# A change to a kernel

A Trainium2 kernel in Tile. Each change is traced through the code before it is run; then its result is given, and at the end why.

## The inputs

From the reference program:

~~~python
D_MODEL = 1024
BATCH = 1
SEQ = 2048
DEPTH = 1
D_INNER = D_MODEL
HEAD_DIM = 64
N_HEADS = D_INNER // HEAD_DIM
N_MIXERS = 2
GRID_W = 64
NA_ROWS = 8
NA_COLS = 16
NA_QBLOCK = 16
NA_KBLOCK = NA_QBLOCK + NA_COLS
DIL_PAIRS = ((128, 1), (512, 4), (2048, 16))
N_DIL_GROUPS = len(DIL_PAIRS)
RMS_EPS = 1e-6
NEG_INF = -1e30
kernel_name = "hybrid_natten_dilated_encoder"
_drawn_inputs = setup_inputs
def setup_inputs(seed: int = 0) -> dict:
    key = jax.random.key(seed)
    ks = jax.random.split(key, 10)
    f32 = jnp.float32
    n_in_a = 4 * D_INNER
    n_in_b = (3 * N_DIL_GROUPS + 1) * D_INNER
    return {
        "x": jax.random.normal(ks[0], (BATCH, SEQ, D_MODEL), f32),
        "norm_0": 1.0 + 0.02 * jax.random.normal(ks[1], (D_MODEL,), f32),
        "w_in_0": jax.random.normal(ks[2], (D_MODEL, n_in_a), f32) * D_MODEL ** -0.5,
        "rpb_0": 0.02 * jax.random.normal(ks[3], (N_HEADS, 2 * NA_ROWS - 1, 2 * NA_COLS - 1), f32),
        "w_out_0": jax.random.normal(ks[4], (D_INNER, D_MODEL), f32) * D_INNER ** -0.5,
        "norm_1": 1.0 + 0.02 * jax.random.normal(ks[5], (D_MODEL,), f32),
        "w_in_1": jax.random.normal(ks[6], (D_MODEL, n_in_b), f32) * D_MODEL ** -0.5,
        "w_out_1": jax.random.normal(ks[7], (D_INNER, D_MODEL), f32) * D_INNER ** -0.5,
        "norm_f": 1.0 + 0.02 * jax.random.normal(ks[8], (D_MODEL,), f32),
    }
def setup_inputs(seed=0):
    import zlib
    import numpy as np
    out = dict(_drawn_inputs(seed))
    spreads = {}
    factors = {'norm_0': 8.0, 'rpb_0': 24.106, 'norm_f': 8.985}
    for name, (base, spread) in spreads.items():
        noise = np.random.default_rng([zlib.crc32(name.encode()), seed]).standard_normal(out[name].shape)
        drawn = base * np.exp(spread * noise) if base else spread * noise
        out[name] = __import__('jax').numpy.asarray(drawn.astype(out[name].dtype))
    for name, factor in factors.items():
        out[name] = (out[name] * factor).astype(out[name].dtype)
    return out
~~~

## The kernel

This version passes the check below. Parts that the changes do not touch are left out, as marked.

~~~python
from contextlib import ExitStack
from types import SimpleNamespace
import numpy as np
import concourse.bass as bass
import concourse.tile as tile
from concourse import mybir
from concourse._compat import with_exitstack
from concourse.masks import make_identity
F32 = mybir.dt.float32
F32R = mybir.dt.float32r
BF16 = mybir.dt.bfloat16
I32 = mybir.dt.int32
AF = mybir.ActivationFunctionType
OP = mybir.AluOpType
PSUM = bass.MemoryType.PSUM
DRAM = bass.MemoryType.DRAM
S, D, H, HD = 2048, 1024, 16, 64
ROWS, GW, KH, KW = 32, 64, 8, 16
NK = D // 128
NU = 4 * D // 256
NP = H // 2
EPS = 1e-6
ROOT = (0.703952253, 2.38924456)
ROOT_K = 2 * (2 * ROOT[0]) ** 2
# ... lines 25 to 31 stand in the diff
GROUPS = [(0, 7), (2, 1), (4, 3), (6, 5)]
FIRST = [0, 0, 1, 2, 3, 4, 5, 6]
WIDE = [2, 3, 3, 3]
BIAS = [(u1 - u0) * 80 for u0, u1 in TYPE_ROWS]
KINDS = {"q": 0, "k": 4, "v": 8, "g": 12}
def bias_tables(rpb):
    out = []
    for t, (u0, u1) in enumerate(TYPE_ROWS):
        T = (0, 1, 3)[t]
        got = []
        for G in (1, 0):
            qr, col, strip, kr, c = np.ogrid[T * 8:T * 8 + 8, :8, :WIDE[G], T * 8 + u0:T * 8 + u1, :8]
            half = []
            for g in GROUPS[G]:
                qc = g * 8 + col
                kc = (FIRST[g] + strip) * 8 + c
                rs = np.clip(qr - KH // 2, 0, ROWS - KH)
                cs = np.clip(qc - KW // 2, 0, GW - KW)
                ok = (kr >= rs) & (kr < rs + KH) & (kc >= cs) & (kc < cs + KW)
                b = rpb[:, np.clip(kr - qr + KH - 1, 0, 2 * KH - 2), np.clip(kc - qc + KW - 1, 0, 2 * KW - 2)]
                half.append(np.where(ok, b, np.float32(NEG)).reshape(NP, 2, 64, -1))
            got.append(np.concatenate(half, axis=2).transpose(0, 2, 1, 3).reshape(NP, 128, -1))
        out += got
    return np.concatenate(out, axis=2)
def linear():
    at, n = {}, 0
    for strips in [(0,), (1, 2), (3, 4), (5, 6), (7,)]:
        for s in range(2):
            for strip in strips:
                for g in range(max(strip - 1, 0), min(strip + 2, 8)):
                    at[s, strip, g] = n
                    n += 1
    return at
@with_exitstack
def build(ctx, tc, x, xr, xt, wg, bias, w_out, n0, nf, out):
    nc = tc.nc
    ctx.enter_context(tc.manual_schedule())
    dram = ctx.enter_context(tc.tile_pool(name="dram", bufs=1, space=DRAM))
    qd = [dram.tile([128, S], F32, name=f"qd{p}") for p in range(NP)]
    kd = [dram.tile([128, S], F32, name=f"kd{p}") for p in range(NP)]
    sgd = [dram.tile([128, S], F32, name=f"sgd{p}") for p in range(NP)]
    vd = [dram.tile([4, S, 128], F32, name=f"vd{u}") for u in range(2)]
    ogd = [dram.tile([128, 4, NP, 128], F32, name=f"ogd{T}") for T in range(4)]
    vsd = {f: dram.tile([4, 128, 512], F32, name=f"vsd{f}") for f in ("S1", "S4")}
    vsp = {f: dram.tile([4, 2, 128, 512], F32, name=f"vsp{f}") for f in ("S2", "S3")}
    vu1 = dram.tile([4, 128, 512], F32, name="vu1")
    wod = {f: dram.tile([128, 4, 2, 512], F32, name=f"wod{f}") for f in ("T1", "T2", "T3", "T4")}
    def pool(name, bufs):
        p = ctx.enter_context(tc.tile_pool(name=name, bufs=bufs))
        return lambda shape, dt, nm: p.tile(shape, dt, name=nm, tag=name)
    one = ctx.enter_context(tc.tile_pool(name="one", bufs=1))
    xs = pool("xs", 32)
    wp = pool("wp", 8)
    raw = pool("raw", 6)
    kp = pool("kp", 2)
    qp = pool("qp", 2)
    vp = pool("vp", 2)
    vhalf = []
    def vh(shape, dt, nm):
        if not vhalf:
            t = vp([128, 1024], dt, nm)
            vhalf.extend((t[:, :512], t[:, 512:]))
        return vhalf.pop(0)
    sp = pool("sp", 2)
    xp = pool("xp", 8)
    mkp = pool("mkp", 1)
    pt = pool("pt", 1)
    mp = pool("mp", 10)
    ep = pool("ep", 2)
    def sixths():
        t = pt([128, 3072], F32R, "sixths")
        return [t[:, i * 512:i * 512 + 512] for i in range(6)]
    lp = pool("lp", 1)
    ev = pool("ev", 8)
    rbp = pool("rbp", 3)
    tiny = ctx.enter_context(tc.tile_pool(name="tiny", bufs=6))
    banks = ctx.enter_context(tc.tile_pool(name="banks", bufs=8, space=PSUM))
    def bank(n, name):
        return banks.tile([128, n], F32, name=name, tag="bank")
    z = ev([128, 512], BF16, "z")
# ... lines 112 to 138 left out
    def load_item(it):
        kind, a, b = it
        t = raws[it] = raw([128, 512], F32, "raw")
# ... lines 142 to 191 left out
    def diagonal(c, home=ev, late=False):
# ... lines 193 to 203 left out
        if home is not ev:
# ... lines 205 to 298 left out
        assert all(k in written for k in keys), keys
# ... lines 300 to 304 left out
    def evac(kind, hp, c, p, then):
        tmp = ev([128, 512], F32, "tmp")
        nc.vector.tensor_tensor(lay(kind, tmp), of(kind, p), lay(kind, rb[c]), OP.mult)
        then.append(lambda: give(kind, hp, c, tmp))
    def give(kind, hp, c, t, bank_=False):
# ... lines 310 to 313 left out
        to, at = (lambda o: lay(kind, o), of(kind, t)) if bank_ else (lambda o: o, t)
        if kind == "g":
            sg = ev([128, 512], F32, "sg")
# ... lines 317 to 320 left out
        if bank_:
            t = ev([128, 512], F32, kind)
# ... lines 323 to 344 left out
    def evac_v(u, t, p):
        v = ev([128, 512], F32, "v")
# ... lines 347 to 354 left out
    def seven_products(us, c0, X1, also):
# ... lines 356 to 358 left out
        made, held = [0], []
        def load_w(n, f, home=raw):
            A[n, f] = home([128, 512], F32, "raw")
# ... lines 362 to 395 left out
        def out_(n, a, c, P, u, then):
            kind, j = us[n]
            tmp = ev([128, 512], F32, "tmp")
# ... lines 399 to 474 left out
    def load_v0(u, a, b, t=None, cols=slice(0, 512), by=nc.sync):
        key = u, a, b
        if key not in VR:
            VR[key] = t or raw([128, 512], F32, "raw")
# ... lines 479 to 502 left out
    def load_s(q, *js):
        for j in js:
# ... lines 505 to 511 left out
            VR[q, j] = t = raw([128, 512], F32, "raw")
# ... lines 513 to 528 left out
    def stage_one():
# ... lines 530 to 538 left out
        slots = {"T1": [(xs, 512)] * 8, "T2": [(mp, 512)] * 8, "T3": [(sp, 512)] * 2 + sixth,
                 "T4": [(mp, 512)] * 2 + [(qp, 512)] * 2 + [(vh, 512)] * 4}
# ... lines 541 to 574 left out
        def value_split(j, f):
            h, l = ev([128, 512], F32R, "vsh"), ev([128, 512], F32R, "vsl")
# ... lines 577 to 685 left out
        for t in range(4):
            u = ev([128, 512], F32, "u1v")
# ... lines 688 to 700 left out
        load_rows(1, range(4), ev)
# ... lines 702 to 753 left out
        load_rows(1, range(4, 8), ev)
# ... lines 755 to 764 left out
        on(16, diagonal, 1, ev, True)
        on(18, spread_rstd, 1)
        on(23, seven.scale_held)
        def ask_pair(a):
            spot = mkp([128, 3, 512], F32, "raw")
# ... lines 770 to 826 left out
        on(N - 6, diagonal, 2, ev, True)
# ... lines 828 to 832 left out
        on(N - 1, diagonal, 3, ev, True)
# ... lines 834 to 837 left out
        def give_v(u, t, p, add):
            v = ev([128, 512], F32, "v")
# ... lines 840 to 844 left out
        def late_value(P, i):
# ... lines 846 to 851 left out
            if P in (6, 7):
                U = U2 if P == 6 else U3
                U[i] = (ev if P == 6 else xp)([128, 512], F32, "u%d" % P)
# ... lines 855 to 887 left out
    def stage_two():
# ... lines 889 to 893 left out
        slots = {"T2": [(mp, 512)] * 8,
                 "T3": [(sp, 512)] * 2 + sixth[:5] + [(qp, 512)],
                 "T4": [(vh, 512)] * 4 + [(mp, 512)] * 2 + [sixth[5], (lp, 512)]}
# ... lines 897 to 915 left out
        def out_split(k, f):
            def g():
                o = OW[{"T1": "B11", "T3": "B12", "T2": "B22", "T4": "B21"}[f]]
                h, l = ev([128, 512], F32R, "oh"), ev([128, 512], F32R, "ol")
# ... lines 920 to 951 left out
        def give_v(u, t, ps, add):
            v = ev([128, 512], F32, "v")
# ... lines 954 to 957 left out
        def values_product(P, i):
# ... lines 959 to 969 left out
            elif P == 6:
                U2[i] = ev([128, 512], F32, "u2")
# ... lines 972 to 1050 left out
    def projections():
        for n, (kind, j, ph, c) in enumerate(halves):
            state["half"] = n
            w = (KINDS[kind] + j, ph)
            for a in range(2):
                if n == len(halves) - 5 and a == 0:
                    for k in range(RES_EARLY):
                        load_res(*turns_[k])
# ... lines 1059 to 1114 left out
    X, PT, ST = {}, {}, {}
    def score_places(cs, R):
        at = {"order": [(C, s) for C in cs for s in range(2)]}
# ... lines 1118 to 1125 left out
    def scores(i, between=None):
# ... lines 1127 to 1139 left out
        ST[i] = st = tiny.tile([128, 12], F32, name="st")
        for j, (C, pst) in enumerate(got):
            X[i, C] = [xp([128, 512], F32, f"x{s}")[:, :R * WIDE[C]] for s in range(2)]
            for s in range(2):
                o = 2 * j + s
                nc.vector.tensor_tensor_reduce(X[i, C][s], pst[s], EM[p, ROW_TYPE[T]][C > 0][s], -1.0, 1e38,
                                               OP.add, OP.min, st[:, o:o + 1])
            if between and j == 0:
                between()
            for s in range(2):
                o = 2 * j + s
                nc.scalar.activation(X[i, C][s], X[i, C][s], AF.Exp, bias=st[:, o:o + 1], scale=-1.0,
                                     accum_out=st[:, 4 + o:5 + o])
    def normalise(i, both=False, between=None):
        st = ST.pop(i)
        nc.vector.reciprocal(st[:, 8:12], st[:, 4:8])
        for j, C in enumerate(pairs[i][2]):
            for s in range(2):
                o = 8 + 2 * j + s
                if both and j:
                    nc.vector.tensor_scalar(X[i, C][s], X[i, C][s], st[:, o:o + 1], None, op0=OP.mult)
                else:
                    nc.gpsimd.tensor_scalar(X[i, C][s], X[i, C][s], st[:, o:o + 1], 1.0, op0=OP.mult, op1=OP.mult)
# ... lines 1163 to 1168 left out
        PT[m] = pt([128, 3072], F32, "pta")
        t = PT[m].rearrange("p (n h c) -> p h n c", h=2, c=64)
        ends = (6, 14, 22)
        size = (6, 8, 8)
        ph = {(b, h): bank(size[b] * 64, f"ph{h}") for b in range(3) for h in range(2)}
        left = {(b, h): size[b] for b in range(3) for h in range(2)}
        def copy(b, h):
            o, i_ = t[:k, h, ends[b] - size[b]:ends[b]], ph[b, h][:k].rearrange("p (n c) -> p n c", c=64)
            if h:
                nc.vector.tensor_copy(o, i_)
            else:
                nc.scalar.activation(o, i_, AF.Copy)
        group = {g: C for C in range(4) for g in GROUPS[C]}
        home = lambda n: sum(n // 2 >= e for e in ends)
        lists = [sorted((home(n), group[g] // 2, n, s, strip, g) for (s, strip, g), n in spots.items() if n % 2 == h) for h in range(2)]
        for two in zip(*lists):
            for h, (b, late_, n, s, strip, g) in enumerate(two):
                q = slice(64 * h, 64 * h + 64)
                o = (n // 2 - ends[b] + size[b]) * 64
                at = (strip - FIRST[g]) * k
                nc.tensor.transpose(ph[b, h][:k, o:o + 64], X[2 * m + late_, group[g]][s][q, at:at + k], ident[q, q])
                left[b, h] -= 1
            for b, h in sorted(left):
                if left[b, h] == 0:
                    left[b, h] = -1
                    copy(b, h)
    def values(m):
        p, T = order[m]
        k = 8 * (KEY_ROWS[T][1] - KEY_ROWS[T][0])
        o = bank(512, "o")
        vt = VT[p, T]
        t = PT[m]
        for C in range(4):
            X.pop((2 * m + C // 2, C))
        for strip in range(8):
            g0, g1 = max(strip - 1, 0), min(strip + 2, 8)
            for s in range(2):
                n = spots[s, strip, g0]
                nc.tensor.matmul(o[s * 64:s * 64 + 64, g0 * 64:g1 * 64], vt[:k, strip, s * 64:s * 64 + 64],
                                 t[:k, n * 64:(n + g1 - g0) * 64], start=strip == 0, stop=strip == 7, skip_group_check=True)
        del VT[p, T]
        og = ev([128, 512], F32, "og")
        nc.vector.tensor_tensor(og, o, SG.pop((p, T)), OP.mult)
        def keep():
            nc.sync.dma_start(ogd[T][:, :, slot(T, p)], og.rearrange("p (i q) -> p i q", i=4))
            written.add(("og", p, T))
            stored_at[p, T] = clock[0]
        store(("og", p, T), 4, keep)
    late = {}
    def late_loads():
        for j in range(2):
            nc.sync.dma_start(accs[j], bass.AP(tensor=nf.tensor, offset=nf.offset + 512 * j,
                                               ap=[[0, 128], [1, 512]]))
            store(("nf", j), 36, lambda j=j: nc.scalar.activation(accs[j], accs[j], AF.Copy, scale=float(D) ** 0.5 * NF_SCALE))
        late["nf"] = accs
    RES, G, Y = {}, {}, {}
    tiles = S // 128
    def og_ready(n):
        T = n // 4
        return all(("og", p, T) in written and clock[0] - stored_at[p, T] >= 12 for p in range(NP))
    def load_og(n):
        T, i = divmod(n, 4)
        must(*[("og", p, T) for p in range(NP)])
        G[n] = t = wp([128, NK, 128], F32, "ograw")
        nc.sync.dma_start(t, ogd[T][:, i])
    def load_res(n, j):
        RES[n, j] = rbp([128, 512], F32, "xr")
        nc.sync.dma_start(RES[n, j], x[n * 128:n * 128 + 128, 512 * j:512 * j + 512])
    def split_og(n):
        t = G[n]
        state["event"] = clock[0]
        h, l = wp([128, NK, 128], F32R, "gh"), wp([128, NK, 128], F32R, "gl")
        for j in range(2):
            s = slice(4 * j, 4 * j + 4)
            nc.scalar.activation(h[:, s], t[:, s], AF.Copy)
            nc.vector.tensor_tensor(l[:, s], t[:, s], h[:, s].bitcast(F32), OP.subtract)
        G[n] = [(h[:, i], l[:, i]) for i in range(NK)]
    squared = [0]
    def add_rows(n, j, ps):
        xr = RES.pop((n, j))
        state["event"] = clock[0]
        if n not in Y:
            Y[n] = [None, None], tiny.tile([128, 8], F32, name="st3")
        y, st = (raw if j and n < 3 else ev)([128, 512], F32, "y"), Y[n][1]
        Y[n][0][j] = y
        if n == tiles - 1:
            cut = [slice(0, 256), slice(256, 512)] if j else [slice(0, 512)]
            for s in cut:
                nc.vector.tensor_tensor(y[:, s], ps[:, s], xr[:, s], OP.add)
            for k, s in enumerate(cut):
                to = st[:, (j if k == 0 else 5):(j if k == 0 else 5) + 1]
                nc.scalar.activation(xr[:, s], y[:, s], AF.Square, scale=0.5 ** 0.5, accum_out=to)
            if j == 0:
                nc.vector.tensor_scalar(st[:, 6:7], st[:, 0:1], 0.5 * D * EPS, None, op0=OP.add)
                nc.scalar.activation(st[:, 7:8], st[:, 6:7], AF.Sqrt)
            else:
                nc.vector.tensor_scalar(st[:, 7:8], st[:, 1:2], st[:, 6:7], None, op0=OP.add)
            w = ev([128, 512], F32, "yw")
            nc.vector.scalar_tensor_tensor(w, y, 0.5 ** 0.5 / NF_SCALE, late["nf"][j], op0=OP.mult, op1=OP.mult)
            Y[n][0][j] = w
            squared[0] += 1
            return
        nc.vector.tensor_tensor(y, ps, xr, OP.add)
        def square():
            nc.scalar.activation(xr, y, AF.Square, scale=0.5 ** 0.5, accum_out=st[:, j:j + 1])
            squared[0] += 1
            if n == tiles - 2:
                w = Y[n][0][j] = ev([128, 512], F32, "yw")
                nc.vector.scalar_tensor_tensor(w, y, 0.5 ** 0.5 / NF_SCALE, late["nf"][j], op0=OP.mult, op1=OP.mult)
        store(("y", n, j), 5, square)
    def finish(n):
        y, st = Y[n]
        h, r, a = st[:, 2:3], st[:, 3:4], st[:, 4:5]
        def root():
            if n == tiles - 1:
                nc.scalar.activation(h, st[:, 5:6], AF.Sqrt, bias=st[:, 7:8], scale=1.0)
                nc.vector.reciprocal(r, h)
                return
            if n >= PLAIN:
                nc.vector.tensor_scalar(h, st[:, 0:1], st[:, 1:2], 0.5 * D * EPS, op0=OP.add, op1=OP.add)
                nc.scalar.activation(h, h, AF.Sqrt)
                nc.vector.reciprocal(r, h)
                if n < tiles - 2:
                    nc.vector.tensor_scalar(r, r, 0.5 ** 0.5 / NF_SCALE, None, op0=OP.mult)
                return
            nc.vector.tensor_scalar(h, st[:, 0:1], st[:, 1:2], 0.5 * D * EPS, op0=OP.add, op1=OP.add)
            nc.vector.tensor_scalar(a.bitcast(I32), h.bitcast(I32), 1, None, op0=OP.arith_shift_right)
            nc.vector.tensor_scalar(r.bitcast(I32), a.bitcast(I32), -1, 0x5EDFFFF9, op0=OP.mult, op1=OP.add)
            nc.vector.scalar_tensor_tensor(a, r, h, r, op0=OP.mult, op1=OP.mult)
            nc.vector.scalar_tensor_tensor(r, a, 0.5 * ROOT[1], r, op0=OP.subtract, op1=OP.mult)
            nc.vector.scalar_tensor_tensor(a, r, h, r, op0=OP.mult, op1=OP.mult)
            nc.vector.scalar_tensor_tensor(a, a, 10 / (3 * ROOT_K), a, op0=OP.subtract, op1=OP.mult)
            nc.vector.scalar_tensor_tensor(r, a, 5 / ROOT_K ** 2, r, op0=OP.add, op1=OP.mult)
        def scale():
            if n >= tiles - 2:
                nc.scalar.activation(y[0], y[0], AF.Copy, scale=r)
                nc.vector.tensor_scalar(y[1], y[1], r, None, op0=OP.mult)
            else:
                for j in range(2):
                    nc.vector.scalar_tensor_tensor(y[j], y[j], r, late["nf"][j], op0=OP.mult, op1=OP.mult)
        def send():
            for j in range(2):
                (nc.scalar if n == tiles - 1 and j == 0 else nc.sync).dma_start(
                    out[n * 128:n * 128 + 128, 512 * j:512 * j + 512], y[j])
        if ended[0]:
            store(("y", n), 12 if n >= tiles - 2 else 13, root)
            store(("y", n), 12 if n == tiles - 2 else 25, scale)
            store(("y", n), 44, send)
        else:
            roots.append((clock[0] + 8, n, root, scale, send))
    roots, rooted = [], []
    ended = [False]
    def run_roots(most=99):
        while roots and most and (roots[0][0] <= clock[0] or ended[0]):
            most -= 1
            _, n, root, scale, send = roots.pop(0)
            root()
            rooted.append((n, scale, send))
    def run_scales():
        while rooted:
            n, scale, send = rooted.pop(0)
            scale()
            store(("y", n), 18, send)
    turns_ = [(0, 0), (1, 0), (2, 0), (0, 1), (1, 1), (2, 1)] + [(n, j) for n in range(3, PLAIN) for j in range(2)]
    place = {}
    for k, (n, j) in enumerate(turns_):
        place.setdefault(n, k)
    ready = dict(loaded=2, split=1, res=RES_EARLY)
    def rows_due():
        n = ready["split"]
        return (n < ready["loaded"] and "turn" in ready and place[n] <= ready["turn"] + 3 and now() - late["loaded_at"][n] >= 40 \
                and sum(1 if hasattr(g, "rearrange") else 2 for g in G.values()) <= 6)
    def split_rows():
        n = ready["split"]
        if rows_due():
            split_og(n)
            ready["split"] += 1
            return True
    def outputs():
        loaded_at = late["loaded_at"] = {0: -1e9, 1: -1e9}
        def more_rows():
            load_res(*turns_[ready["res"]])
            ready["res"] += 1
        def ahead(k, i=0):
            n = ready["loaded"]
            if n < PLAIN and place[n] <= k + 4 and og_ready(n):
                load_og(n)
                loaded_at[n] = now()
                ready["loaded"] += 1
            if ready["res"] < min(squared[0] + RES_BUFS, k + 3, len(turns_)):
                more_rows()
            n = ready["split"]
            ready["turn"] = k
            if ended[0] and n < ready["loaded"] and place[n] <= k + 2 and now() - loaded_at[n] >= 28:
                split_og(n)
                ready["split"] += 1
        for k, (n, j) in enumerate(turns_):
            while n >= ready["loaded"]:
                ahead(k)
                if n >= ready["loaded"]:
                    yield None
            while n >= ready["split"]:
                split_og(ready["split"])
                ready["split"] += 1
            p = bank(512, "po")
            who = {slot(n // 4, q): q for q in range(NP)}
            for i in range(NK):
                gh, gl = G[n][i]
                q = who[i]
                while (q, j) not in woh:
                    consume(1, True)
                if k < 6 and i % 2 == 0:
                    consume(1)
                nc.tensor.matmul(p, gh, woh[q, j], start=(i == 0), stop=False)
                yield 1
                nc.tensor.matmul(p, gl, woh[q, j], start=False, stop=False)
                yield 1
                nc.tensor.matmul(p, gh, wol[q, j], start=False, stop=(i == NK - 1))
                yield 1
                ahead(k, i)
            while k >= ready["res"]:
                more_rows()
            add_rows(n, j, p)
            if j == 1:
                del G[n]
                finish(n)
    PAIRS = [(n, n + 1) for n in range(PLAIN, tiles - 2, 2)] + [(tiles - 1, tiles - 2)]
    LEADERS = 3
    A, F, B, U, V = {}, {}, {}, {}, {}
    TF = {}
    plain_of = {"B11": (0, 0), "B21": (1, 0), "B22": (1, 1)}
    def land(where, homes):
        for (f, k, i), h in zip(where, homes):
            TF.setdefault(f, [[None, None] for _ in range(4)])[k][i] = h
            nc.sync.dma_start(h.bitcast(F32), wod[f][:, k, i])
    parts7 = [(f, k, i) for f in ("T3", "T1", "T4") for k in range(4) for i in range(2)]
    def land_first():
        spot = mkp([128, 3, 512], F32R, "t")
        land(parts7[:10], [spot[:, i] for i in range(3)] + [kp([128, 960], F32R, "t")[:, :512]] +
             [mp([128, 512], F32R, "t") for _ in range(4)] + [p([128, 512], F32R, "t") for p in (sp, lp)])
    def land_rest():
        land(parts7[10:17], [kp([128, 960], F32R, "t")[:, :512]] + [mp([128, 512], F32R, "t") for _ in range(6)])
        for f in ("A21", "A22"):
            load_rows_of(0, f, vh)
    def land_T2():
        for f in ("A21", "A22"):
            load_rows_of(1, f, vh)
# ... lines 1416 to 1422 left out
    def load_rows_of(m, f, home=None):
# ... lines 1424 to 1426 left out
        A[m, f] = (home or raw)([128, 512], F32, "raw")
# ... lines 1428 to 1444 left out
    def second_p1(m, src):
        V[m] = rbp([128, 512], F32, "xp1")
        nc.scalar.activation(V[m], src, AF.Copy)
        add_rest(PAIRS[m][1], 1, V[m])
    def rows_product(m, P):
        n0, n1 = PAIRS[m]
        if P in (1, 6, 5):
            B[m, P] = bank(512, "py")
            for Q in {1: (2,), 6: (7, 4), 5: (3,)}[P]:
                B[m, Q] = B[m, P]
        t = F.pop((m, P))
        f = uses[P][1]
        for k in range(4):
            c = slice(k * 128, k * 128 + 128)
            xh, xl = TF[f][k]
            for i, (a, b) in enumerate(((0, xh), (0, xl), (1, xh))):
                nc.tensor.matmul(B[m, P], t[:, a, c], b, start=P in (1, 6, 5) and k == 0 and i == 0, stop=k == 3 and i == 2,
                                 skip_group_check=True)
                due(1)
        if P == 1:
            U[m, 1] = (xp if m == 2 else ep)([128, 512], F32, "p1")
            nc.scalar.activation(U[m, 1], B[m, 1], AF.Copy)
            if m >= LEADERS:
                second_p1(m, B[m, 1])
        elif P == 2:
            add_rows(n0, 0, B[m, 2])
        elif P in (6, 7):
            U[m, P] = xp([128, 512], F32, "u")
            nc.vector.tensor_tensor(U[m, P], B[m, P], U[m, 1] if P == 6 else V[m], OP.add)
            RES[(n0, 1) if P == 6 else (n1, 1)] = U[m, P]
            if P == 6:
                add_rest(n0, 1, U[m, 6])
                add_rest(n1, 0, U[m, 1])
                RES[n1, 0] = U[m, 1]
        elif P == 5:
            add_rows(n1, 1, B[m, 5])
        elif P == 4:
            add_rows(n1, 0, B[m, 4])
            finish(n1)
        else:
            add_rows(n0, 1, B[m, 3])
            finish(n0)
    def rows_by_seven():
        for f, (r, c) in plain_of.items():
            TF[f] = [(woh[4 * r + k, c], wol[4 * r + k, c]) for k in range(4)]
        E, LEAD = LEADERS, 5
        seq = [(m, P) for P in (1, 2) for m in range(E)]
        seq += [(0, 6), (1, 6), (0, 7), (0, 5), (1, 7), (0, 4), (1, 5), (0, 3), (1, 4), (2, 6), (1, 3), (2, 7), (2, 5)]
        for m in range(E, len(PAIRS)):
            seq += [(m, 1), (m - 1, 3), (m - 1, 4), (m, 6), (m, 2), (m, 7), (m, 5)]
        seq += [(len(PAIRS) - 1, 4), (len(PAIRS) - 1, 3)]
        todo = {}
        def on(i, f, *a):
            todo.setdefault(i, []).append((f, a))
        for i, f in ((0, "S1"), (0, "S2"), (1, "S3"), (3, "S4")):
            on(i, sum_rows, 0, f)
        for i, f in ((2, "S1"), (2, "S2"), (3, "S3"), (4, "S4")):
            on(i, sum_rows, 1, f)
        for i, f in ((8, "S1"), (9, "S2"), (10, "S3"), (12, "S4")):
            on(i, sum_rows, 2, f)
        for m in range(E, len(PAIRS)):
            s = seq.index((m, 6)) - 1
            for d, f in ((-12, "A11"), (-10, "A21"), (-9, "A22"), (-7, "A12")) if m == E else \
                    ((-10, "A11"), (-10, "A21"), (-10, "A22"), (-8, "A12")):
                on(s + d, load_rows_of, m, f)
            for d, f in ((-6, "S1"), (-5, "S2"), (-3, "S3"), (-1, "S4")):
                on(s + d, sum_rows, m, f)
            on(s - 2, load_rest_of, m)
        for i, m in ((4, 0), (5, 1), (7, 2)):
            on(i, lambda m=m: second_p1(m, U[m, 1]))
        for i, s in enumerate(seq):
            if i >= 2 * E:
                on(i - LEAD, form_rows, *s)
        land_T4()
        for m in range(E):
            form_rows(m, 2)
        for i, (m, P) in enumerate(seq):
            rows_product(m, P)
            for d in sorted(todo):
                if d <= i:
# ... lines 1525 to 1531 stand in the diff
    amount[1] += first
    for m in range(8, 24):
        amount[m] += 1.5 if m % 2 == 0 else -1.5
    calm_debt = 3
    amount += [(96 * (12 - len(units_two)) + 48 * PLAIN - sum(amount) - first - end_of_it) / (cycles - 25)] * (cycles - 25) + [end_of_it]
    fill = projections()
    outs = outputs()
    credit = [0.0]
    alive = [True]
    def feed(n, calm=0):
        credit[0] += n
        while credit[0] > 0 or credit[0] > -calm_debt and clock[0] - state["event"] < calm:
            if alive[0]:
                got = next(fill, None)
                if got is None:
                    alive[0] = False
                    continue
            else:
                got = next(outs, None)
                if got is None:
                    due(max(credit[0], 0.0))
                    credit[0] = min(credit[0], 0.0)
                    return
            credit[0] -= got
            due(got)
    def later_loads(fs, lag, step):
        for k, f in enumerate(fs):
            store(("load",), lag + k * step, f)
    def all_loads():
        while any(e[1][0] == "load" for e in later):
            later.pop(0)[2]()
    def begin(m):
        all_loads()
        quiet[0] = False
        if m >= 1:
            later_loads([lambda: load_sg(*order[m - 1])], 1, 0)
        if m == cycles - 1:
            later_loads([land_first], 1.5, 0)
            later_loads([lambda f=f, i=i: load_rows_of(i, f) for i in ((2, 0, 1) if PLAIN <= 6 else (0, 1)) for f in ("A11", "A12")], 10, 0.5)
        if m == cycles:
            later_loads([land_rest], 4, 0)
        if m < cycles:
            later_loads([lambda: load_v(*order[m])], 4, 0)
        if m + 1 < cycles:
            nx = order[m + 1]
            later_loads([load_q(*nx), load_k(*nx)], 7, 5)
            if (nx[0], ROW_TYPE[nx[1]]) not in EM:
                later_loads(load_bias(nx[0], ROW_TYPE[nx[1]]), 3, 1.5)
    stage_one()
    stage_two()
    attending[0] = True
    for m in range(cycles + 1):
        a = amount[m] - 8
        begin(m)
        feed(8)
        if m:
            due_here = []
            quiet[0] = True
            if a < 12 and m > 8 and m % 2:
                normalise(2 * m - 1, True, lambda: due_here.append(split_rows() or consume(1, turn=True)))
            else:
                normalise(2 * m - 1, True)
            most, behind = 99 if a > 12 else 0 if rows_due() else 1, bool(rooted)
            run_scales()
            if not (behind or any(due_here)):
                run_roots(most)
            for k in range(3):
                if m == 1 and k == 2:
                    pass
                elif a > 12 or not any(due_here) and (k < 1 or k < 2 and m > 8 and m % 2 == 0):
                    got = split_rows()
                    due_here.append(got)
                    if not got:
                        consume(1, turn=True)
                    elif a < 12 and m % 2 == 0 and len(items) - state["used"] == 8:
                        feed(a * 0.2)
                        consume(1, turn=True)
                feed(a * 0.2)
        else:
            feed(a * 0.6)
# ... lines 1612 to 1669 left out
~~~

## The check

Each version is built for the chip and then run in the instruction-level simulator with its race detector on. The run must end, and the outputs must be finite and agree with the reference within bounds. A version can fail by a data race, a semaphore race, a deadlock, NaN or inf, wrong values, a read of memory that it has not written, or a refusal by the build. The simulator fills memory that was never written with NaN and refuses most reads of bytes that still belong to an earlier tile. Tile gives a tile its slot at its first write; tiles of one tag take their slots in the order in which the code first writes them, while other ready work may be reordered; a deadlock over slots is found when the kernel is built.

## Change 1, to the kernel above

~~~diff
--- before.py
+++ after.py
@@ -25,7 +25,7 @@
 NF_SCALE = -2 * ROOT[0] * 0.375 * ROOT_K ** 2
 NEG = -1e30
 RES_BUFS, RES_EARLY = 3, 1
-PLAIN = 6
+PLAIN = 4
 KEY_ROWS = [(0, 11), (4, 19), (12, 27), (20, 32)]
 ROW_TYPE = [0, 1, 1, 2]
 TYPE_ROWS = [(0, 11), (-4, 11), (-4, 8)]
@@ -1525,7 +1525,7 @@
                     for f, a in sorted(todo.pop(d), key=lambda e: e[0] is form_rows):
                         f(*a)
     cycles = len(order)
-    dense, end_of_it = 16.5, 24
+    dense, end_of_it = 13.6, 24
     amount = [dense] * 25
     first = 16
     amount[0] -= first / 2
~~~

### Trace

1. Hunk one alters `PLAIN = 6` to `4`. It touches `turns_`, `PAIRS`, the matmul budget, and through them the raw, rbp, ev, ep, xp and wp tags. Hunk two alters `dense` from 16.5 to 13.6, so it changes how many projection and output matmuls each cycle issues. No shape, PSUM tag or DRAM tile is named.

2. Lists. `tiles` is 16. `turns_` falls from 12 entries to 8: (0,0),(1,0),(2,0),(0,1),(1,1),(2,1),(3,0),(3,1). `PAIRS` grows from 5 to 6: (4,5),(6,7),(8,9),(10,11),(12,13),(15,14). Every tile 0..15 is still produced once. Is any row lost? No: the ranges meet at 4.

3. Sources. Pairs 0, 1 and 2 formerly read T=1,2,2 and now read T=1,1,2, so no later T is asked for. Plain rows read only T=0. This place closes.

4. Steady state of `rows_by_seven`. Pair 5 repeats the seven-step block that pair 4 already used. In ep the order is U of pairs 0,1,3,4,5, so pair 5 takes pair 3's slot. U[3,1] is last used through `add_rows(n1, 0, ...)` at (3,4), which lies in pair 4's block, before (5,1). It closes.

5. Budget. With 8 heads pairs and 4 T, `cycles` is 32 and `amount` has 25+7+1 entries. The old first 25 sum to 412.5-8+16 = 420.5. If three units remain (288), the old tail is (576-460.5)/7 = 16.5, equal to the old `dense`, which supports that count. The new sum is 348, and the tail is (480-388)/7 = 13.14. Values stay positive and `a` is about 5. Whether slower projections still precede every `load_q` rests on lines left out.

6. Position of outputs near the end. The budget is built to end with the last turn, and `end_of_it` is 24, one turn of 8*3 matmuls. At `begin(31)` about 13.1+24 = 37 units remain. Turn 5, (2,1), ends with two turns, 48 units, remaining, so about 11 units before `begin(31)`, inside m=30. Formerly six turns, 144 units, followed it.

7. Who owns raw then? `y, st = (raw if j and n < 3 else ev)(...)` puts the j=1 halves of tiles 0, 1 and 2 in raw, which has 6 slots. At m=31 `load_rows_of(i, f) for i in ((2, 0, 1) if PLAIN <= 6 else (0, 1)) for f in ("A11", "A12")` runs with lag 10 and step 0.5. With no home given, `(home or raw)` makes six raw tiles, all six slots. Their sums are formed only by `sum_rows` in `rows_by_seven`, after the cycles, so all six live together. The raw half of tile 2 must therefore be released before the sixth load.

8. When is that half released? `finish(2)` is called in m=30 with `ended[0]` false, so it appends `clock[0] + 8` to `roots`. In m=30 about 6 units of `feed(8)` follow, short of 8, so the root most likely runs in m=31. `run_scales()` stands before `run_roots(most)` in each cycle, so the scale comes a cycle after the root, in m=32. The send is stored 18 later. Even with the root already in m=30, the scale falls after `feed(8)` of m=31, and a send 18 units on falls in m=32.

9. When are the six loads issued? At units 10 to 12.5 of m=31, and at the latest in `all_loads()` at `begin(32)`. Both precede the send of tile 2 in code order. Could another slot serve? No: six tiles need six slots. Could an early send of tile 1 help? It ends at 72 left, in m=28, and its send is itself near unit 13 of m=31; tile 2 remains in any case.

10. Consequence. The last load waits for a slot whose release waits for `nc.sync` to send y, written later under `tc.manual_schedule()`. If the load is on the same sync queue, it stands in front of the send. The load's engine stands in a line left out, but slots are handed out in the code's order. With PLAIN=6 tile 2 was sent many cycles earlier, so the passing version never met this.

11. Other places. rbp, the `st` columns and the last pair's finish order are unchanged in form. No new operand is made.

12. Forecast: the sixth raw load needs tile 2's slot before tile 2 can be sent, a cycle over slots found at the build. Hidden pacing lines leave some room, since about one cycle and a half of earlier progress would clear it.

Verdict before the run: it deadlocks (chance of passing: 30 in 100).

### Result

The version deadlocked.

~~~text
DeadlockException: Deadlock detected!
Tile raw_10511 (needed by I-10512, InstDMACopy from kernel.py::1428) is waiting for a slot of tag 'raw' (without tag= or offset=, a tile's tag is its name) of pool 'raw' (bufs=6); all of that tag's slots are held by raw_10501, raw_10504, raw_10506, raw_10509, y_10294, y_9958.
If the tiles on a line above must be live at the same time, raise bufs= for their tag or give some of them another tag.
  line 1665, in kernel: with tile.TileContext(nc) as tc:
~~~

## Trying a fix

Steps 7 to 10 found it. Four loads, raw_10501 to raw_10509, and two halves, y_9958 and y_10294, fill bufs=6; raw_10511 is already the fifth load. Those halves are likely tiles 1 and 2. The literal `n < 3` must follow `PLAIN`, so both move to ev.

~~~diff
--- before.py
+++ after.py
@@ -1250,5 +1250,5 @@
         if n not in Y:
             Y[n] = [None, None], tiny.tile([128, 8], F32, name="st3")
-        y, st = (raw if j and n < 3 else ev)([128, 512], F32, "y"), Y[n][1]
+        y, st = (raw if j and n < PLAIN - 3 else ev)([128, 512], F32, "y"), Y[n][1]
         Y[n][0][j] = y
         if n == tiles - 1:
~~~

With `PLAIN` 4 only tile 0 keeps a raw half, and the message no longer lists a third y, so six loads fit. In ev about four y tiles overlap, as they did for tiles 3 to 5 in the passing version; the last two plain tiles then also used ev alone. The risk is left-out ev tiles, or another pacing fault hidden until now near the start of the pairs. Chance of passing: 72 in 100.

The patched version passed the check.

The run confirms that with tiles 1 and 2 out of raw the six loads fit and ev holds their halves; the patched version was not run on a chip. It cures the fault and keeps both lines of the change, giving up only ev slots. The cause's "must follow `PLAIN`" is too strong: a plain `n < 1` is the same here. The forecast's four overlapping ev tiles rest on left-out pacing, and no run counts them.

## Why change 1 failed

The message shows the fifth load without a slot while two y halves hold theirs. The rule behind it, that under `manual_schedule` an instruction cannot wait for a slot that only a later instruction on the same engine frees, is inferred from the call's name and this stop. The sends of the y halves stand after the loads that need their slots. With `PLAIN = 6`, six turns followed the turn that ends tile 2 and gave the sends time to come first; `PLAIN = 4` leaves two.

On a chip. The build stops while the instructions are being ordered, so no program exists and nothing reaches a chip.

The trace in hindsight. Steps 6 to 9 decided it: six loads need every raw slot while y halves are unsent. Step 12 is false in "the sixth raw load needs tile 2's slot": the fifth load stops first. Step 10's "The last load waits for a slot" is false in the same way. Step 9's own figures already gave this, with tile 1's send near unit 13 and the loads half a unit apart from 10, so that the fifth is due at 12.

The budget in step 5 assumed three remaining units, and the lag of stored work lies in left-out lines; the result agrees with both. The queue doubt of step 10 stays: the message names the slot wait alone. The left-out pacing did not clear the cycle. That a cycle and a half of earlier progress would do is doubtful on the trace's own budget: tile 1 ends 24 units, about 1.8 cycles, before tile 2, and its send near unit 13 still comes after the sixth load at 12.5.

To carry over. When a change shortens the work between a tile's first write and a later burst that needs every slot of its tag, recount in issue order where each old holder's last use is written against each new first write.
